# A change to a kernel

A Trainium2 kernel in Tile. Each change is traced through the code before it is run; then its result is given, and at the end why.

## The inputs

From the reference program:

~~~python
D_MODEL = 1024
BATCH = 1
SEQ = 256
DEPTH = 2
GRID_W = 64
CTX_LEN = 256
EPS = 1e-6
ROPE_BASE = 10000.0
MLA_HEADS = 8
MLA_NOPE = 64
MLA_ROPE = 32
MLA_V = 64
MLA_Q_RANK = 256
MLA_KV_RANK = 128
Q_BLOCK = 128
RET_HEADS = 4
RET_DK = 64
RET_DV = 128
RET_CHUNK = 128
GLA_HEADS = 4
GLA_DK = 64
GLA_DV = 128
GLA_GATE_RANK = 16
GLA_TAU = 16.0
GLA_CHUNK = 64
N_BRANCH = 3
BRANCH_W = 512
D_FF = 2816
N_EXPERTS = 8
TOP_K = 2
N_DENSE = (DEPTH + 1) // 2
N_MOE = DEPTH // 2
IN_SPLITS = (
    MLA_Q_RANK, MLA_KV_RANK, MLA_ROPE,
    RET_HEADS * RET_DK, RET_HEADS * RET_DK, RET_HEADS * RET_DV, RET_HEADS * RET_DV,
    GLA_HEADS * GLA_DK, GLA_HEADS * GLA_DK, GLA_HEADS * GLA_DV, GLA_HEADS * GLA_DV,
    2 * GLA_GATE_RANK,
    N_BRANCH * D_MODEL,
)
IN_TOTAL = sum(IN_SPLITS)
kernel_name = 'hybrid_mla_retnet_gla_moe_prefix_dit'
~~~

The reference program's inputs, by name, type and shape:

~~~text
x: float32 [1, 256, 1024]
c: float32 [1, 1024]
ctx: float32 [1, 256, 1024]
c_ctx: float32 [1024]
mod_w: float32 [2, 1024, 6144]
mod_b: float32 [2, 6144]
norm1_w: float32 [2, 1024]
norm2_w: float32 [2, 1024]
w_in: float32 [2, 1024, 6592]
mla_q_norm: float32 [2, 256]
mla_w_uq: float32 [2, 256, 768]
mla_kv_norm: float32 [2, 128]
mla_w_ukv: float32 [2, 128, 1024]
ret_decay_logit: float32 [2, 2, 4]
ret_norm_w: float32 [2, 512]
gla_w_gate: float32 [2, 2, 16, 256]
gla_b_gate: float32 [2, 2, 256]
gla_norm_w: float32 [2, 512]
w_branch: float32 [2, 3, 512, 1024]
w_out: float32 [2, 1024, 1024]
ffn_w_gate: float32 [1, 1024, 2816]
ffn_w_up: float32 [1, 1024, 2816]
ffn_w_down: float32 [1, 2816, 1024]
moe_router: float32 [1, 1024, 8]
moe_w_gate: float32 [1, 8, 1024, 2816]
moe_w_up: float32 [1, 8, 1024, 2816]
moe_w_down: float32 [1, 8, 2816, 1024]
final_norm_w: float32 [1024]
~~~

## The kernel

This version passes the check below. Parts that the changes do not touch are left out, as marked.

~~~python
from contextlib import ExitStack
import numpy as np
import concourse.bass as bass
import concourse.tile as tile
from concourse import mybir
F32 = mybir.dt.float32
F32R = mybir.dt.float32r
I32 = mybir.dt.int32
AF = mybir.ActivationFunctionType
OP = mybir.AluOpType
AX = mybir.AxisListType.X
D = 1024
KT = D // 128
CTX = 256
NT = 4
EPS = 1e-6
GRID_W = 64
IN_TOTAL = 6592
C_CQ, C_RQ, C_RK, C_RV, C_RG, C_GQ, C_GK, C_GV, C_GR, C_GZ, C_BG = (
    0, 416, 672, 928, 1440, 1952, 2208, 2464, 2976, 3488, 3520)
FF = 2816
NFT = FF // 128
NE = 8
MLA_SCALE = 96.0 ** -0.5
S1 = ((3, 2, 2), 5, 9)
S2 = ((16, 1, 1), 6, 1)
PARTS = {"S": (32,), "L": (64,), "M": (64, 32), "H": (128,), "B": (128, 32)}
KINDS = "LMSBMLMS"
SLOTS = {k: sum(v) for k, v in PARTS.items()}
OVER = "H"
GROUPS = [(0, 8), (8, 8), (16, 6)]
UNITS = [(p, g) for ps in ((0,), (1,), (2, 3), (4,), (5,), (6,), (7,)) for g in range(3) for p in ps]
AHEAD = 2
MODS = 16
GLUE = 100000
PACE = 2.05, 1.7, 1.65
def _constants():
# ... lines 38 to 40 left out
    def put(name, a):
        a = np.asarray(a, f).reshape(128, -1)
        off[name] = (sum(c.shape[1] for c in cols), a.shape[1])
        cols.append(a)
    put("ident", np.eye(128))
    def angles(pos, half):
        inv = (f(10000.0) ** (-np.arange(half, dtype=f) / f(half))).astype(f)
        ang = pos.astype(f)[:, None] * inv[None, :]
        return np.cos(ang).astype(f), np.sin(ang).astype(f)
# ... lines 50 to 53 left out
        cc, sc = angles(pos % GRID_W, 8)
# ... lines 55 to 68 left out
    same = (s_ // 64) == blk
    def rng(lo, hi):
        return ((s_ > lo) & (s_ <= hi)).astype(f)
# ... lines 72 to 74 left out
    def rng2(lo, hi):
        return ((s_ >= lo) & (s_ < hi)).astype(f)
    c = blk * 64 + 32
    bwd = [rng2(i_, 128), rng2(0, i_), rng2(i_, c) - rng2(c, i_),
           np.where(i_ < 64, rng2(i_, 64), rng2(64, i_))]
    put("gm0", np.concatenate(fwd, 1) / 16.0)
    put("gm1", np.concatenate(bwd, 1) / 16.0)
    put("mfb", np.concatenate([np.where(same, (i_ >= s_), 1.0), same & (i_ <= s_)], 1))
    put("upper", s_ < i_)
    put("iota", np.broadcast_to(1 + np.arange(128), (128, 128)))
    put("iota64", np.broadcast_to(65 + np.arange(128) % 32, (128, 128)))
    put("iota128", np.broadcast_to(129 + np.arange(128) % 32, (128, 128)))
    e = np.arange(8)
    put("place", np.broadcast_to(e, (128, 8)))
    put("tie", np.broadcast_to(7 - np.arange(7), (128, 7)))
    rank = np.empty(7)
    rank[sorted(range(7), key=lambda j: -SLOTS[KINDS[j + 1]])] = np.arange(7)
    put("rankat", np.broadcast_to(rank, (128, 7)))
    put("cap", np.broadcast_to([SLOTS[c] for c in KINDS], (128, 8)))
    put("elt", np.broadcast_to((e[None, :] < e[:, None]).reshape(1, 64), (128, 64)))
    return np.ascontiguousarray(np.concatenate(cols, 1)), off
CST, COFF = _constants()
class Cols:
    def __init__(s, t, c0):
        s.t, s.c0 = t, c0
    def __getitem__(s, i):
        p, n, c = i
        return s.t[p, n, c.start - s.c0:(512 if c.stop is None else c.stop) - s.c0]
class Kern:
    def __init__(s, tc, A, out):
        s.tc, s.nc, s.A, s.out = tc, tc.nc, A, out
        s.n = 0
        s.nw, s.every = 0, 0
        s.wq = None
        s.queue, s.last_mm = [], None
    def t(s, pool, shape, dt=F32, tag=None, bufs=None):
        s.n += 1
        kw = {} if bufs is None else {"bufs": bufs}
        return pool.tile(list(shape), dt, name=f"{tag}_{s.n}", tag=tag, **kw)
    def ps(s, tag):
        return s.t(s.pp, [128, 512], F32, tag, s.psb[tag])
    def cst(s, name, shape=None):
        return s.cm[name]
    def consts(s, pool, names):
        o0 = COFF[names[0]][0]
        o1 = sum(COFF[names[-1]])
        c = s.t(pool, [128, o1 - o0], F32, "c_" + names[0], 1)
        s.nc.gpsimd.dma_start(c, s.A["cst"][:, o0:o1])
        for n in names:
            o, w = COFF[n]
            s.cm[n] = c[:, o - o0:o - o0 + w]
    def region(s, name, **kw):
        return s.tc.tile_pool(name=f"{name}{s.n}", bufs=1, reuse_waits="tile", **kw)
    def load(s, out, in_):
        s.last = s.nc.sync.dma_start(out, in_).ins
    def copy(s, eng, out, in_):
        if eng == "a":
            s.nc.scalar.copy(out, in_)
        else:
            s.nc.vector.tensor_copy(out, in_)
    def split(s, hi, lo, src):
        h = s.nc.scalar.copy(hi, src)
        l = s.nc.vector.tensor_tensor(lo, src, hi.bitcast(F32), OP.subtract)
        return h.ins, l.ins
    def weight(s, src, scale=None, more=None):
        a, b0 = src.shape[1], src.shape[2]
        b = b0 + (0 if more is None else more.shape[2])
        hi = s.t(s.ring, [128, a, b], F32R, "wh", s.rb[1])
        lo = s.t(s.ring, [128, a, b], F32R, "wl", s.rb[2])
        st = -(-a // s.rp)
        for k in range(0, a, st):
            n = min(st, a - k)
            raw = s.t(s.ring, [128, n, b], F32, "raw", s.rb[0])
            s.load(raw[:, :, :b0], src[:, k:k + n])
            if more is not None:
                s.load(raw[:, :, b0:], more[:, k:k + n])
            if scale is None:
                s.split(hi[:, k:k + n], lo[:, k:k + n], raw)
            else:
                for j in range(n):
                    f = scale[:, k + j:k + j + 1]
                    s.nc.scalar.mul(hi[:, k + j], raw[:, j], f)
                    s.nc.vector.scalar_tensor_tensor(lo[:, k + j], raw[:, j], f, hi[:, k + j].bitcast(F32),
                                                     OP.mult, OP.subtract)
        return hi, lo
    def mm3(s, ps, l, r, first, last):
        m = s.nc.tensor.matmul
        m(ps, l[0], r[0], start=first, stop=False)
        m(ps, l[0], r[1], start=False, stop=False)
        s.last_mm = m(ps, l[1], r[0], start=False, stop=last).ins
    def mmw(s, ps, items, first, last, wleft):
        m = s.nc.tensor.matmul
        ops = []
        for l, r in items:
            ops.append((l[0], r[0]))
            ops.append((l[0], r[1]) if wleft else (l[1], r[0]))
        for l, r in items:
            ops.append((l[1], r[0]) if wleft else (l[0], r[1]))
        for i, (l, r) in enumerate(ops):
            s.last_mm = m(ps, l, r, start=first and i == 0, stop=last and i == len(ops) - 1).ins
    def later(s, n, f):
        s.queue.append([n, f])
    def step(s):
        for e in s.queue:
            e[0] -= 1
        s.flush(0)
    def flush(s, n=99):
        due = [f for k, f in s.queue if k <= n]
        s.queue = [e for e in s.queue if e[0] > n]
        for f in due:
            with s.tc.issue_after(s.last_mm):
                f()
    def side_by_side(s, ops):
        last = None
        for args, kw in ops:
            with ExitStack() as es:
                if last is not None:
                    es.enter_context(s.tc.issue_after(last))
                    es.enter_context(s.tc.high_priority(offset=GLUE))
                last = s.nc.tensor.matmul(*args, **kw).ins
    def rsqrt(s, out, v, n):
        s.nc.vector.tensor_scalar(v, v, EPS, None, OP.add)
        s.nc.gpsimd.tensor_tensor(out, v, s.mhalf[:, :n], OP.pow)
    def small(s, n, tag="sm"):
        return s.t(s.cp, [128, n], F32, f"{tag}{n}", 6)
    def start(s):
        nc, A = s.nc, s.A
        cp = s.cp
        s.cm = {}
        s.consts(cp, ["ident", "sel2"])
        s.ident = s.cst("ident")
        s.vrow = {}
        s.nrow = 0
        s.vcol = cp.tile([128, 72], F32, name="vcol")
        s.vectors(nc.scalar, ("c", "c_ctx"))
        th = s.t(s.sb, [128, 512], F32, "th", 4)[:, :16]
        nc.scalar.activation(th, s.vcol[:, 0:16], AF.Tanh, scale=0.5)
        nc.vector.scalar_tensor_tensor(th, th, 1.0, s.vcol[:, 0:16], OP.add, OP.mult)
        s.cond = cp.tile([128, KT, 2], F32, name="cond")
# ... lines 214 to 217 left out
        s.mhalf = cp.tile([128, 8], F32, name="mhalf")
        nc.gpsimd.memset(s.mhalf, -0.5)
        s.one = cp.tile([128, 1], F32, name="one")
        nc.gpsimd.memset(s.one, 1.0)
        s.vectors(nc.scalar, ("norm1_w", "norm2_w"))
    def vectors(s, q, names):
        nc = s.nc
        rows = s.t(s.sb, [128, 128], F32, "t2", s.nt2)
        r0 = s.nrow
        for name in names:
# ... lines 228 to 240 left out
    def head_norms(s):
        s.vectors(s.nc.gpsimd, ("mla_q_norm", "mla_kv_norm", "ret_norm_w", "gla_norm_w"))
        s.hn = s.cp.tile([128, 16], F32, name="hn")
        r0 = s.vrow["ret_norm_w"][0]
        s.nc.vector.tensor_scalar(s.hn, s.vcol[:, r0:r0 + 16], 0.5, None, OP.mult)
    def vc(s, name, l, per):
        r = s.vrow[name][0] + l * per
        return s.vcol[:, r:r + per]
    def mod_start(s):
        nc = s.nc
        rows = s.t(s.sb, [96, 128], F32, "t2", s.nt2)
        nc.scalar.dma_start(rows, s.A["mod_b"].rearrange("l (r p) -> (l r) p", p=128))
        ps = s.ps("tr")
        nc.tensor.transpose(ps[:, :96], rows, s.ident[:96, :96])
        s.bcol = s.cp.tile([128, 2, 48], F32, name="bcol")
        nc.vector.tensor_copy(s.bcol, ps[:, :96].rearrange("p (l r) -> p l r", l=2))
        s.modc = [s.cp.tile([128, 48, 2], F32, name=f"modc{l}") for l in range(2)]
        nc.gpsimd.memset(s.modc[1], 0.0)
        s.mdone, s.mchain, s.mrun = (0, 0), s.mod_chain(), True
    def mod_load(s, raw, l, c, n):
        s.load(raw, s.A["mod_w"][l].rearrange("(k p) c -> p k c", p=128)[:, :, c * 128:(c + n) * 128])
        return l, c, n, raw
    def mod_mm(s, l, c, n, raw):
        nc = s.nc
        ps = s.ps("mm")
        w = n * 128
        for k in range(KT):
            j = 32 * (k % 4)
            nc.tensor.matmul(ps[j:j + 32, :w], s.cond32[:, k, :], raw[:, k, :], start=(k < 4), stop=(k >= 4))
        part = s.t(s.sb, [128, 512], F32, "t2", s.nt2)
        nc.scalar.copy(part[:, :w], ps[:, :w])
        return l, c, n, part
    def mod_fin(s, l, c, n, part):
        nc = s.nc
        pt = s.ps("mm")
        for b in range(n):
            nc.tensor.matmul(pt[:, 2 * b:2 * b + 2], part[:, b * 128:(b + 1) * 128], s.cst("sel2"),
                             start=True, stop=True)
        nc.vector.tensor_tensor(s.modc[l][:, c:c + n, :], pt[:, :2 * n].rearrange("p (b s) -> p b s", b=n),
                                s.bcol[:, l, c:c + n].unsqueeze(2).to_broadcast([128, n, 2]), OP.add)
    def mod_chain(s):
        nc = s.nc
        def load(l, c, q):
            raw = s.t(s.sb, [128, 2, 512], F32, "mraw", 1)
            s.load(raw, s.A["mod_w"][l].rearrange("(k p) c -> p k c", p=128)[:, 2 * q:2 * q + 2, c * 128:c * 128 + 512])
            return raw
        def sums(acc, raw, q, m):
            for j in range(2):
                k = 2 * q + j
                for st in range(m):
                    f = s.cond[:, k, st:st + 1]
                    if k == 0:
                        nc.scalar.mul(acc[:, st], raw[:, j], f)
                    else:
                        nc.vector.scalar_tensor_tensor(acc[:, st], raw[:, j], f, acc[:, st], OP.mult, OP.add)
        def rows(acc, m):
            ps = s.ps("mm")
            w = m * 128
            for b in range(4):
                nc.tensor.matmul(ps[32 * b:32 * b + 32, :w], s.one.to_broadcast([128, 32]), acc[:, :, b * 128:(b + 1) * 128],
                                 start=True, stop=True)
            part = s.t(s.sb, [128, 512], F32, "t2", s.nt2)
            nc.scalar.copy(part[:, :w], ps[:, :w])
            return part
        def cols(l, c, part, m):
            pt = s.ps("mm")
            for st in range(m):
                nc.tensor.transpose(pt[:, st * 128:(st + 1) * 128], part[:, st * 128:(st + 1) * 128], s.ident)
            nc.vector.tensor_tensor(s.modc[l][:, c:c + 4, :m],
                                    pt[:, :m * 128].rearrange("p (s b r) -> p b s r", s=m, r=32)[:, :, :, 0],
                                    s.bcol[:, l, c:c + 4].unsqueeze(2).to_broadcast([128, 4, m]), OP.add)
            s.mdone = (l, c + 4)
        todo = [(l, c) for l in range(2) for c in range(0, 48, 4) if (l, c) >= (0, 16)]
        raw = load(*todo[0], 0)
        fin = None
        for i, (l, c) in enumerate(todo):
            m = 1 if (l, c) >= (1, 16) else 2
            yield
# ... lines 319 to 335 left out
    def tick(s):
        s.nw += 1
        if s.every and s.nw // s.every > (s.nw - 1) // s.every:
            s.trickle()
    def trickle(s):
        if s.mrun and next(s.mchain, "end") == "end":
            s.mrun = False
    def mod_until(s, l, c):
        while s.mdone < (l, c):
            next(s.mchain)
    def mod_scale(s, l, part, w, out=None, k0=0, k1=KT):
        out = s.t(s.cp, [128, KT, 2], F32, "cola", 2) if out is None else out
        n = k1 - k0
        s.nc.vector.scalar_tensor_tensor(out[:, k0:k1], s.modc[l][:, part * 8 + k0:part * 8 + k1], 1.0,
                                         w[:, k0:k1].unsqueeze(2).to_broadcast([128, n, 2]), OP.add, OP.mult)
        return out
    def mod_shift(s, l, part):
        return s.modc[l][:, part * 8:part * 8 + 8]
    def mod_rows(s, l, part, k, f=1.0, pool=None):
        nc = s.nc
        g = s.t(pool or s.rg, [128, 1024], F32, f"grow{k}", 1)
        for j in range(2):
            ps = s.ps("sc")
            for b in range(4):
                i = part * 8 + j * 4 + b
                nc.tensor.matmul(ps[:, b * 128:(b + 1) * 128], s.modc[l][:, i, k:k + 1].to_broadcast([128, 128]),
                                 s.ident, start=True, stop=True)
            nc.scalar.mul(g[:, j * 512:(j + 1) * 512], ps, f)
        return g
    def norm_xn(s, x, out):
        nc = s.nc
        v, r = s.small(1), s.small(1)
        nc.scalar.activation(out, x, AF.Square, scale=1.0 / 32.0, accum_out=v)
        s.rsqrt(r, v, 1)
        nc.vector.tensor_scalar(out, x, r, None, OP.mult)
        return r
# ... lines 372 to 376 left out
            def tile(t, x):
                if t % 2 == 0:
                    xt = s.s8(F32, (128, 2, 1024))
                    xn[t], xn[t + 1] = xt[:, 0], xt[:, 1]
                s.norm_xn(x, xn[t])
                if t == 1:
                    N.u = s.u_tiles()
                for j, n in enumerate((n1 if t == 1 else n0) if t % 2 else ()):
                    s.later(n, lambda k=2 * j: s.u_part(N.u, xn, a, b, t < 2, k))
            @staticmethod
            def rest():
                for k in range(0, KT, 2):
                    s.u_part(N.u, xn, a, b, 0, k)
        return N
    def u_tiles(s):
        return s.t(s.sb, [128, KT, 512], F32R, "uh", 1), s.t(s.sb, [128, KT, 512], F32R, "ul", 1)
# ... lines 393 to 423 left out
    def nat(s, chunks, n, act, tiles, evac):
        jobs = []
        for t in tiles:
            a, b = n(t) if callable(n) else (0, n)
            def items(c, t=t, a=a, b=b):
                hi, lo, k0, nk = c
                sl = slice(t * 128, (t + 1) * 128)
                return [((act[0][:, k0 + k, sl], act[1][:, k0 + k, sl]), (hi[:, k, a:b], lo[:, k, a:b]))
                        for k in range(nk)]
            jobs.append((lambda ps, a=a, b=b: ps[:, a:b], items, False, lambda ps, t=t: evac(t, ps)))
        s.pairs(chunks, jobs)
    def cols(s, chunks, act, c0, evac):
        jobs = []
        for m in range(4):
            a = c0(m) if callable(c0) else c0
            def items(c, m=m, a=a):
                hi, lo, k0, nk = c
                sl = slice(m * 128, (m + 1) * 128)
                return [((hi[:, k, sl], lo[:, k, sl]), (act[0][:, k0 + k, a:512], act[1][:, k0 + k, a:512]))
                        for k in range(nk)]
            jobs.append((lambda ps, a=a: ps[:, a:], items, True, lambda ps, m=m: evac(m, ps)))
        s.pairs(chunks, jobs)
    def tra(s, chunks, m0, M, act, c0, c1, ps=None):
        ps = s.ps("mm") if ps is None else ps
        kk = sum(c[3] for c in chunks)
        i = 0
        for hi, lo, k0, nk in chunks:
            s.mmw(ps[:M, c0:c1], [((hi[:, k, m0:m0 + M], lo[:, k, m0:m0 + M]),
                                   (act[0][:, k0 + k, c0:c1], act[1][:, k0 + k, c0:c1])) for k in range(nk)],
                  i == 0, i + nk == kk, True)
            i += nk
        s.tick()
        return ps
    def wcols(s, w, c0, n, scale=None, more=None):
        K = w.shape[0] // 128
        v = w.rearrange("(k p) c -> p k c", p=128)
        step = min(K, max(1, 2048 // n))
        out = []
        for k0 in range(0, K, step):
            nk = min(step, K - k0)
            hi, lo = s.weight(v[:, k0:k0 + nk, c0:c0 + n], None if scale is None else scale[:, k0:k0 + nk],
                              more=more and v[:, k0:k0 + nk, more[0]:sum(more)])
            out.append((hi, lo, k0, nk))
        return out
    def rope(s, x, nh, w, half, cos, sin):
# ... lines 469 to 483 left out
        nc.vector.tensor_tensor(x, a, b, OP.add)
    def s8(s, dt=F32, shape=(128, 4, 512)):
        return s.t(s.sb, shape, dt, "s8", s.ns8)
    def two(s, c0, dt=F32):
        if c0:
            b = s.s8(dt, (128, 2, 4, 512 - c0))
            return [Cols(b[:, i], c0) for i in range(2)]
        return [Cols(s.s8(dt), 0) for i in range(2)]
# ... lines 492 to 497 left out
        def evac(t, ps):
            qq = t in TQ
            v, r = s.small(2), s.small(2)
            j = s.t(s.sb, [128, 512], F32, "t2", s.nt2)
            if qq:
                nc.scalar.activation(j[:, :256], ps[:, 0:256], AF.Square, scale=1.0 / 16.0, accum_out=v[:, 0:1])
            nc.scalar.activation(j[:, 256:384], ps[:, 256:384], AF.Square, scale=128.0 ** -0.5,
                                 accum_out=v[:, 1:2])
            lo = 0 if qq else 1
            s.rsqrt(r[:, lo:2], v[:, lo:2], 2 - lo)
            cn = s.t(s.sb, [128, 512], F32, "t2", s.nt2)
            if qq:
                nc.vector.tensor_scalar(cn[:, 0:256], ps[:, 0:256], r[:, 0:1], None, OP.mult)
            nc.vector.tensor_scalar(cn[:, 256:384], ps[:, 256:384], r[:, 1:2], None, OP.mult)
            both = s.t(s.sb, [128, 2, 32], F32, "kr", NT)
            kr, s.gz[t] = both[:, 0:1], both[:, 1]
            s.kr[t] = kr
            nc.scalar.copy(both.rearrange("p a b -> p (a b)"), ps[:, 384:448])
            if t >= 2:
                s.rope(kr, 1, 32, 8, s.cst("mcos")[:, (t - 2) * 32:(t - 1) * 32],
                       s.cst("msin")[:, (t - 2) * 32:(t - 1) * 32])
            def rest():
                pt = s.ps("tr")
                b0 = 0 if qq else 2
                for b in range(b0, 3):
                    nc.tensor.transpose(pt[:, b * 128:(b + 1) * 128], cn[:, b * 128:(b + 1) * 128], s.ident)
                sl = slice(t * 128, (t + 1) * 128)
                s.split(s.cqh[:, b0:3, sl], s.cql[:, b0:3, sl],
                        pt[:, b0 * 128:384].rearrange("p (b q) -> p b q", q=128))
            s.later(2, rest)
        ch = s.wcols(A["w_in"][l], 0, 416, more=(C_GZ, 32))
        s.nat(ch, 448, u, range(NT), evac)
    def mla_up(s, l, TQ):
# ... lines 531 to 534 left out
        kT = [s.s8(F32, (96, 4, 512)) for _ in range(2)]
        vv = s.s8()
        def turn(n, dst, sl):
            for g in range(2):
                pt = s.ps("tr")
                for h in range(4):
                    nc.tensor.transpose(pt[:96, h * 128:(h + 1) * 128], n[:, g * 4 + h, :], s.ident)
                s.copy("v" if g else "a", dst[g][:, :, sl], pt[:96].rearrange("p (h q) -> p h q", h=4))
        for t in range(NT):
# ... lines 544 to 546 left out
            if t in TQ:
# ... lines 548 to 559 left out
                if t >= 2:
                    s.rope(qn[:, :, 64:96], 8, 32, 8, s.cst("mcos")[:, (t - 2) * 32:(t - 1) * 32],
                           s.cst("msin")[:, (t - 2) * 32:(t - 1) * 32])
                s.later(2, lambda qn=qn, sl=sl: turn(qn, qT, sl))
            kn = s.t(s.rg, [128, 8, 96], F32, "qn", 2)
# ... lines 565 to 580 left out
    def mla_attn(s, qT, kT, vv, need_ctx):
# ... lines 582 to 585 left out
        for hp in range(4):
            po = s.ps("sc")
            for q0, nk in streams:
# ... lines 589 to 596 left out
                        ps = s.ps("sc")
# ... lines 598 to 612 left out
                s.side_by_side([((po[hh * 64:hh * 64 + 64, q0 * 128:q0 * 128 + 256],
                                  vv[:, j, (hp * 2 + hh) * 64:(hp * 2 + hh + 1) * 64], pTs[hh][:, j, :]),
                                 dict(start=(j == 0), stop=(j == nk - 1)))
                                for j in range(nk) for hh in (1, 0)])
            s.split(yh[:, hp, c0:], yl[:, hp, c0:], po[:, c0:])
        return yh, yl
    def silu_gate(s, l, c, o, u, TQ):
        nc = s.nc
        def evac(t, ps):
            th = s.t(s.sb, [128, 512], F32, "th", 4)
            nc.scalar.activation(th, ps, AF.Tanh, scale=0.5)
            nc.vector.scalar_tensor_tensor(th, th, 1.0, ps, OP.add, OP.mult)
            nc.vector.tensor_tensor(o[:, t], o[:, t], th, OP.mult)
        s.nat(s.wcols(s.A["w_in"][l], c, 512), 512, u, TQ, evac)
    def ret_in(s, l, u, TQ):
        nc, A = s.nc, s.A
        qkT = s.s8()
        def evac(t, ps):
            lo = 0 if t in TQ else 256
            x = s.t(s.sb, [128, 512], F32, "t2", s.nt2)
            s.copy("a", x[:, lo:], ps[:, lo:])
            if t >= 2:
                s.rope(x.rearrange("p (h d) -> p h d", d=64), 8, 64, 32,
                       s.cst("rcos")[:, (t - 2) * 32:(t - 1) * 32], s.cst("rsin")[:, (t - 2) * 64:(t - 1) * 64])
            def rest():
                pt = s.ps("tr")
                b0 = lo // 128
                for b in range(b0, 4):
                    nc.tensor.transpose(pt[:, b * 128:(b + 1) * 128], x[:, b * 128:(b + 1) * 128], s.ident)
                s.copy("v", qkT[:, b0:, t * 128:(t + 1) * 128], pt[:, lo:].rearrange("p (b q) -> p b q", q=128))
            s.later(3, rest)
        s.nat(s.wcols(A["w_in"][l], C_RQ, 512), lambda t: (0 if t in TQ else 256, 512), u, range(NT), evac)
        return qkT
    def ret_decay(s):
        nc = s.nc
        x = s.t(s.sb, [128, 512], F32, "t2", s.nt2)[:, :16]
        src = s.A["ret_decay_logit"].rearrange("l d h -> (l d h)").unsqueeze(0).to_broadcast([128, 16])
        nc.gpsimd.dma_start(x, src)
        e = s.t(s.sb, [128, 512], F32, "t2", s.nt2)[:, :16]
        nc.scalar.activation(e, x, AF.Abs)
        nc.scalar.activation(e, e, AF.Exp, scale=-1.0)
        nc.scalar.activation(e, e, AF.Ln, bias=1.0)
        s.lg = s.cp.tile([128, 16], F32, name="rlg")
        nc.vector.scalar_tensor_tensor(s.lg, x, 0.0, e, OP.min, OP.subtract)
        s.lgn = s.cp.tile([128, 16], F32, name="rlgn")
        nc.vector.tensor_scalar(s.lgn, s.lg, -1.0, None, OP.mult)
        s.lg256 = s.cp.tile([128, 16], F32, name="rl256")
        nc.vector.tensor_scalar(s.lg256, s.lg, 256.0, None, OP.mult)
    def ret_D(s, l, h, ctx):
        nc = s.nc
        f, b = l * 8 + h, l * 8 + 4 + h
        d = s.cst("dist")
        D = s.t(s.rg, [128, 512], F32, "D", 3)
        tmp = s.t(s.sb, [128, 512], F32, "t2", s.nt2)
        if ctx:
            nc.scalar.activation(D, d, AF.Exp, bias=s.lg256[:, f:f + 1], scale=s.lg[:, f:f + 1])
# ... lines 669 to 677 left out
    def ret_core(s, l, qkT, rv, out, need_ctx):
# ... lines 679 to 681 left out
        for h in range(4):
            pr, hh = h // 2, h % 2
            if hh == 0:
                Ams = [s.t(s.rg, [128, 6, 256], F32, "retA", 2) for _ in range(2)]
                for kts, q0, ctx, o in blocks:
                    if o != 4 or not need_ctx:
                        Ds = [s.ret_D(l, h + y, ctx) for y in range(2)]
                    pss = [s.ps("sc") for _ in range(2)]
                    s.side_by_side([((pss[y][:, j * 256:(j + 1) * 256],
                                      qkT[64 * y:64 * y + 64, 2 + pr, kt * 128:(kt + 1) * 128],
                                      qkT[64 * y:64 * y + 64, pr, q0:q0 + 256]), dict(start=True, stop=True))
                                    for j, kt in enumerate(kts) for y in (1, 0)])
                    for ps, A_, D in zip(pss, Ams, Ds):
                        nc.vector.scalar_tensor_tensor(A_[:, o:o + 2].rearrange("p a b -> p (a b)"), ps, 0.125, D,
                                                       OP.mult, OP.mult)
            Am = Ams[hh]
            O = s.ps("sc")
            for t in range(T0, NT):
                srcs = [(0, 0), (1, 1)] if t < 2 else [(2, 0), (3, 1), (4, 2), (5, 3)]
                q0 = (t % 2) * 128
                for i, (a, kt) in enumerate(srcs):
                    nc.tensor.matmul(O[:, t * 128:(t + 1) * 128], Am[:, a, q0:q0 + 128],
                                     rv[:, kt, h * 128:(h + 1) * 128], start=(i == 0), stop=(i == len(srcs) - 1))
# ... lines 705 to 716 left out
    def yT(s, y, tiles):
        nc = s.nc
        yh, yl = s.two(tiles[0] * 128, F32R)
        def turn(t):
            pt = s.ps("tr")
            for b in range(4):
                nc.tensor.transpose(pt[:, b * 128:(b + 1) * 128], y[:, t, b * 128:(b + 1) * 128], s.ident)
            sl = slice(t * 128, (t + 1) * 128)
            s.split(yh[:, :, sl], yl[:, :, sl], pt.rearrange("p (b q) -> p b q", q=128))
        for i, t in enumerate(tiles):
            s.later(2 + i, lambda t=t: turn(t))
        return yh, yl
    def gla_gate(s, l):
        nc, A = s.nc, s.A
        gzw = s.s8(F32, (33, 2, 512))
        gz, wg = gzw[:, 0], gzw[:, 1]
        nc.gpsimd.memset(gz[32:33], 1.0)
        nc.gpsimd.memset(wg, 0.0)
        for d in range(2):
            nc.gpsimd.dma_start(wg[16 * d:16 * d + 16, 256 * d:256 * d + 256], A["gla_w_gate"][l, d])
        nc.gpsimd.dma_start(wg[32:33, :], A["gla_b_gate"][l].rearrange("d c -> (d c)").unsqueeze(0))
        pt = s.ps("tr")
        for t in range(NT):
            nc.tensor.transpose(pt[:32, t * 128:(t + 1) * 128], s.gz[t], s.ident)
        s.copy("a", gz[0:32], pt[0:32])
        return gzw
    def gla_in(s, l, u, TQ, gzw):
        nc, A = s.nc, s.A
        gz, wg = gzw[:, 0], gzw[:, 1]
        c0 = TQ[0] * 128
        la, e = s.s8(), s.s8()
        for t in range(NT):
            ps = s.ps("mm")
            nc.tensor.matmul(ps, gz[:, t * 128:(t + 1) * 128], wg, start=True, stop=True)
            nc.scalar.activation(e[:, t], ps, AF.Abs)
            nc.vector.tensor_scalar(la[:, t], ps, 0.0, None, OP.min)
        nc.scalar.activation(e, e, AF.Exp, scale=-1.0)
        nc.scalar.activation(e, e, AF.Ln, bias=1.0)
        nc.vector.tensor_tensor(la, la, e, OP.subtract)
        gqk = s.s8()
        def evac(m, ps):
            if m < 2:
                nc.scalar.mul(gqk[:, m, c0:], ps[:, c0:], 0.125)
            else:
                s.copy("a", gqk[:, m], ps)
        s.cols(s.wcols(A["w_in"][l], C_GQ, 512), u, lambda m: c0 if m < 2 else 0, evac)
        gv = s.s8()
        s.nat(s.wcols(A["w_in"][l], C_GV, 512), 512, u, range(NT), lambda t, ps: s.copy("a", gv[:, t], ps))
        return la, gqk, gv
    def gla_states(s):
        S = []
        for d in range(2):
            S.append([])
            for p in range(2):
                S[d].append([])
                for v in range(2):
                    x = s.t(s.rg, [128, 256], F32, f"S{d}{p}{v}", 1)
                    s.nc.gpsimd.memset(x, 0.0)
                    S[d][p].append(x)
        return S
    def gla_core(s, la, gqk, gv, out, need_ctx):
        nc = s.nc
        S = s.gla_states()
        order = {0: [0, 1, 2, 3], 1: [1, 0, 3, 2]}
        ver = [0, 0]
        seen = [0, 0]
        pre = {}
        def prep(t, d, q_on):
            r = []
            buf = s.s8(F32, (128, 2, 5, 128))
            for p in range(2):
                pa = s.ps("sc")
                w = 512 if q_on else 256
                nc.tensor.matmul(pa[:, :w], la[:, t, d * 256 + p * 128:d * 256 + (p + 1) * 128],
                                 s.cst(f"gm{d}")[:, :w], start=True, stop=True)
                ex = s.t(s.rg, [128, 5, 128], F32, "gex", 2)
                nc.scalar.activation(ex[:, :w // 128].rearrange("p a b -> p (a b)"), pa[:, :w], AF.Exp)
                sl = slice(t * 128, (t + 1) * 128)
                q, k = gqk[:, p, sl], gqk[:, 2 + p, sl]
                dec = s.t(s.sb, [128, 1], F32, "gdec", 8)
                e = 127 if d == 0 else 0
                nc.vector.tensor_copy(dec, ex[:, 0, e:e + 1])
                kk = buf[:, p, 0:2]
                qq = off = None
                if q_on:
                    nc.scalar.activation(ex[:, 4], pa[:, 256:384], AF.Exp, scale=-1.0)
                    qq = buf[:, p, 2:4]
                    nc.vector.tensor_tensor(qq, q.unsqueeze(1).to_broadcast([128, 2, 128]), ex[:, 0:3:2], OP.mult)
                    nc.vector.tensor_tensor(kk, k.unsqueeze(1).to_broadcast([128, 2, 128]), ex[:, 1:5:3], OP.mult)
                    off = buf[:, p, 4]
                    a, b = (slice(64, 128), slice(0, 64)) if d == 0 else (slice(0, 64), slice(64, 128))
                    nc.vector.tensor_tensor(off[:, a], q[:, a], ex[:, 3, a], OP.mult)
                    nc.vector.tensor_tensor(off[:, b], k[:, b], ex[:, 3, b], OP.mult)
                else:
                    nc.vector.tensor_tensor(kk[:, 0], k, ex[:, 1], OP.mult)
                r.append((qq, kk, off, dec))
            pre[t, d] = r
        def update(t, d):
            r = pre[t, d]
            pt = s.ps("tr")
            for p in range(2):
                nc.tensor.transpose(pt[:, p * 128:(p + 1) * 128], r[p][1][:, 0], s.ident)
            kn = s.t(s.rg, [128, 256], F32, "gkn", 2)
            s.copy("a", kn, pt[:, :256])
            pd = s.ps("sc")
            for p in range(2):
                nc.tensor.matmul(pd[:, p * 256:(p + 1) * 256], kn[:, p * 128:(p + 1) * 128],
                                 gv[:, t, p * 256:(p + 1) * 256], start=True, stop=True)
            o, n = S[d], seen[d]
            for p in range(2):
                old, new = o[p][n % 2], o[p][(n + 1) % 2]
# ... lines 828 to 836 left out
        def state(d):
            return None if seen[d] == 0 else [S[d][p][seen[d] % 2] for p in range(2)]
        def output(t, sts):
            am = s.t(s.rg, [128, 4, 128], F32, "gA", 1)
            v4 = lambda x: x.rearrange("p (h q) -> p h q", h=4)
            Xs = [s.ps("sc") for g in range(2)]
# ... lines 843 to 858 left out
            s.side_by_side(ops)
            for g, X in enumerate(Xs):
                ab = s.t(s.sb, [128, 512], F32, "t2", s.nt2).rearrange("p (h q) -> p h q", h=2)
                nc.vector.tensor_tensor(ab, X.rearrange("p (h q) -> p h q", h=2),
                                        s.cst("mfb").unsqueeze(1).to_broadcast([128, 2, 256]), OP.mult)
                nc.vector.tensor_tensor(am[:, g::2], ab[:, :, 0:128], ab[:, :, 128:256], OP.add)
            O = s.ps("sc")
            for p in range(2):
# ... lines 867 to 873 left out
                for h in (2 * p, 2 * p + 1):
                    nc.tensor.matmul(O[:, h * 128:(h + 1) * 128], am[:, h], gv[:, t, h * 128:(h + 1) * 128],
                                     start=False, stop=True, skip_group_check=True)
            sq = s.t(s.sb, [128, 512], F32, "t2", s.nt2)
            nc.scalar.activation(sq, O, AF.Square, scale=128.0 ** -0.5)
            v, r = s.small(4), s.small(4)
# ... lines 880 to 908 left out
    def gates(s, l, i, half, u, c0):
        ths = []
        def evac(m, ps):
            th = s.t(s.sb, [128, 512], F32, "th", 4)
            s.nc.scalar.activation(th[:, c0:], ps[:, c0:], AF.Tanh, scale=0.5)
            ths.append(th)
        s.cols(s.wcols(s.A["w_in"][l], C_BG + i * 1024 + half * 512, 512), u, c0, evac)
        return ths
    def branch(s, l, i, half, y, u, z, c0, scale, ths):
        nc, A = s.nc, s.A
        def evac(m, ps):
            th = ths[m]
            zz = z[half][:, m, c0:]
            if i == 0:
                nc.vector.scalar_tensor_tensor(zz, th[:, c0:], 1.0, ps[:, c0:], OP.add, OP.mult)
            else:
                nc.vector.scalar_tensor_tensor(th[:, c0:], th[:, c0:], 1.0, ps[:, c0:], OP.add, OP.mult)
                nc.vector.tensor_tensor(zz, zz, th[:, c0:], OP.add)
        s.cols(s.wcols(A["w_branch"][l, i], half * 512, 512, scale), y, c0, evac)
    def zsplit(s, z, c0):
        zh, zl = [], []
        for half in range(2):
            h, lo = s.two(c0, F32R)
            for m in range(4):
                s.split(h[:, m, c0:], lo[:, m, c0:], z[half][:, m, c0:])
            zh.append(h)
            zl.append(lo)
        return zh, zl
    def gated_add(s, x, ps, g, eng=None):
        tmp = s.t(s.sb, [128, 512], F32, "t2", s.nt2)
        s.nc.vector.tensor_tensor(tmp, ps, g, OP.mult)
        (eng or s.nc.vector).tensor_tensor(x, x, tmp, OP.add)
    def out_proj(s, l, z, x, g, tiles, then=None):
        A = s.A
# ... lines 943 to 947 left out
                def items(c, t=t):
                    hi, lo, k0, nk = c
                    sl = slice(t * 128, (t + 1) * 128)
                    return [((zh[k0 // 4][:, k, sl], zl[k0 // 4][:, k, sl]), (hi[:, k], lo[:, k])) for k in range(nk)]
                def evac(ps, t=t):
                    s.gated_add(x[t][:, half * 512:(half + 1) * 512], ps,
                                g[0 if t >= 2 else 1][:, half * 512:(half + 1) * 512])
                    if half and then:
                        then(t, x[t])
                jobs.append((lambda ps: ps, items, False, evac))
            s.pairs(w, jobs)
    def ffn(s, v, x, gate, between, then):
# ... lines 960 to 962 left out
        for f0, nf in [(0, 2)] + [(f, 4) for f in range(2, NFT, 4)]:
            hh, hl = s.s8(F32R), s.s8(F32R)
            for m in range(nf):
                if m % 2 == 0:
                    G = s.wcols(wg, (f0 + m) * 128, 256)
                    U = s.wcols(wu, (f0 + m) * 128, 256)
# ... lines 969 to 974 left out
                else:
                    pg = s.tra(G, o, 128, v, 0, 512)
                    pu = s.tra(U, o, 128, v, 0, 512)
                h = s.t(s.sb, [128, 512], F32, "t2", s.nt2)
                nc.scalar.activation(h, pg, AF.Silu)
                nc.vector.tensor_tensor(h, h, pu, OP.mult)
                s.split(hh[:, m], hl[:, m], h)
            W = [s.weight(dv[:, f0:f0 + nf, half * 512:(half + 1) * 512]) for half in range(2)]
            if f0 == 0:
# ... lines 984 to 998 left out
    def router(s):
        nc = s.nc
        s.bl = s.cp.tile([128, NE], F32, name="bl")
        ps = s.ps("mm")
        for k in range(KT):
            nc.tensor.matmul(ps[:, :NE], s.mb[:, k, 0:1].to_broadcast([128, 128]), s.rw[:, k], start=(k == 0),
                             stop=(k == KT - 1))
        nc.vector.tensor_copy(s.bl, ps[:, :NE])
        nc.vector.tensor_tensor(s.rw, s.rw, s.ma[:, :, 0:1].to_broadcast([128, KT, NE]), OP.mult)
# ... lines 1008 to 1011 left out
            s.lt, s.rr = s.ps("sc"), []
# ... lines 1013 to 1023 left out
        nc.scalar.activation(s.s8(F32, (128, 1024)), x, AF.Square, scale=1.0 / 32.0, accum_out=v)
        s.rsqrt(r, v, 1)
        s.rr.append(r)
    def route(s, x):
        nc, A = s.nc, s.A
        def norm(i):
            nc.scalar.mul(s.xs[i], x[2 + i], s.rr[i])
# ... lines 1031 to 1034 left out
        L = s.t(s.rg, [128, 2, NE], F32, "lg", 1)
# ... lines 1036 to 1055 left out
        pp = s.ps("sc")
        nc.tensor.matmul(pp[:, 0:16], s.cst("upper"), sel.rearrange("p i e -> p (i e)"), start=True, stop=False)
        nc.tensor.matmul(pp[:, 8:16], s.ones, sel[:, 0], start=False, stop=True)
        pc = s.ps("sc")
# ... lines 1060 to 1074 left out
    def order(s):
        nc = s.nc
        V, N = s.V, NE - 1
        with s.tc.issue_after(s.last_oh):
            nc.vector.tensor_copy(V[:, 4], s.pc[:, 0:8])
        W = s.W = s.t(s.hp, [128, 6, NE], F32, "W", 1)
        nc.vector.tensor_copy(W[:, :, 0], V[:, :, N])
        key, rank = s.small(8), s.small(8)
        at = s.t(s.rg, [128, N, N], F32, "at", 2)
# ... lines 1084 to 1087 left out
        at = s.t(s.rg, [128, N, N], F32, "at", 2)
# ... lines 1089 to 1099 left out
    def background(s):
        if s.bg and next(s.bg[0], "end") == "end":
            s.bg.pop(0)
    def finish(s):
        while s.bg:
            s.background()
    def onehots(s, part, n, first, pos, gate):
# ... lines 1107 to 1110 left out
        OHT = part["oht"] = s.t(s.rg, [128, 256], F32, f"oht{n}", {32: 4, 64: 2, 128: 1}[n])
        part["gs"] = s.t(s.rg, [128, 1], F32, f"gs{n}", 4)
        OH = part["oh"] = [s.t(s.rg, [128, 128], F32, "oh", 4) for i in range(2)]
# ... lines 1114 to 1151 left out
    def dispatch(s, st, pos, gate, kind):
        parts = st["parts"] = []
        first = 0
        for n in PARTS[kind]:
            part = dict(n=n)
            parts.append(part)
            yield from s.onehots(part, n, first, pos, gate)
            yield from s.gather(part, n)
            first += n
        st["ready"] = True
    def moe_weights(s, units, kinds, expert):
        prev, w = None, {}
        def down(wd, f0, nf):
            for f in range(f0, f0 + nf, 2):
                yield wd[:, f:f + 2]
# ... lines 1167 to 1182 left out
    def ahead(s):
        while len(s.wq) <= AHEAD:
            src = next(s.wgen, None)
            if src is None:
                break
            raw = s.t(s.ring, [128, src.shape[1], src.shape[2]], F32, "raw", s.rb[0])
            s.load(raw, src)
            s.wq.append(raw)
        return s.wq.pop(0)
    def gate_up(s, st, f0, nf):
        return (s.full_gate_up if st["parts"][0]["n"] == 128 else s.few_gate_up)(st, f0, nf)
    def few_gate_up(s, st, f0, nf):
# ... lines 1195 to 1209 left out
        for ps in pss:
            h.append([])
            for x in ps:
                t = s.t(s.sb, [128, 512], F32, "t2", s.nt2)
                s.copy("av"[eng], t[:, :w], x[:, :w])
                eng = 1 - eng
                h[-1].append(t)
        return st, f0, nf, h
    def full_gate_up(s, st, f0, nf):
# ... lines 1219 to 1224 left out
        for w in range(2):
            pss = [s.ps("mm"), s.ps("mm")]
            px = [s.ps("mm") for _ in more]
            for k0 in range(0, KT, 2):
# ... lines 1229 to 1238 left out
                if k0 % 4:
                    s.background()
            for i, (ps, r, e) in enumerate([(ps, 128, e - a) for ps, (a, e) in zip(pss, cut)] + [(ps, v, 256) for ps in px]):
                if w == 0:
                    h.append(s.t(s.sb, [128, 512], F32, "t2", s.nt2))
                    nc.scalar.activation(h[i][:r, :e], ps[:r, :e], AF.Silu)
                else:
                    nc.vector.tensor_tensor(h[i][:r, :e], h[i][:r, :e], ps[:r, :e], OP.mult)
        return st, f0, nf, h
    def hidden(s, st, f0, nf, h):
        nc = s.nc
        hbs = []
        if st["parts"][0]["n"] == 128:
            hb = s.t(s.rg, [128, 8, 128], F32, "hb128", 1)
            for b, f in enumerate(range(0, nf, 4)):
                c = min(4, nf - f)
                pt = s.ps("tr")
# ... lines 1256 to 1270 left out
        for part, hp in zip(st["parts"], h):
            n = part["n"]
            hb = s.t(s.rg, [128, 8, n], F32, f"hb{n}", 1)
            for b, x in enumerate(hp):
                pt = s.ps("tr")
                for m in range(mh):
                    nc.tensor.transpose(pt[:, m * 128:(m + 1) * 128], x[:, m * 128:(m + 1) * 128], s.ident)
                pv = pt[:, :mh * 128].rearrange("p (m c) -> p m c", c=128)
                t = s.t(s.sb, [128, 512], F32, "t2", s.nt2)[:, :256].rearrange("p (m c) -> p m c", m=4)
                nc.scalar.activation(t[:, :mh], pv[:, :, 0:64], AF.Silu)
                if n == 64:
# ... lines 1282 to 1288 left out
    def weighed(s, part, ps, out):
        for half in range(2):
            r, c = slice(64 * half, 64 * half + 64), slice(512 * half, 512 * half + 512)
            s.nc.vector.scalar_tensor_tensor(out[r], ps[r], part["gs"][r], s.gr[r, c], OP.mult, OP.mult)
        part["y"] = out
# ... lines 1294 to 1340 left out
    def combine(s, st):
        nc = s.nc
        for i in range(2):
            sl = slice(i * 128, (i + 1) * 128)
            pss = [s.ps("tr"), s.ps("tr")]
            for q, part in enumerate(st["parts"]):
                for half, ps in enumerate(pss):
                    r = slice(64 * half, 64 * half + 64)
                    kw = dict(start=(q == 0), stop=(q == len(st["parts"]) - 1))
                    if part["n"] == 128:
                        nc.tensor.matmul(ps, part["oht"][:, sl], part["y"][half], **kw)
                    else:
                        nc.tensor.matmul(ps, part["oht"][r, sl], part["y"][r], **kw)
            for half, ps in enumerate(pss):
                x = s.acc[i][:, half * 512:(half + 1) * 512]
                nc.vector.tensor_tensor(x, x, ps, OP.add)
            yield
    def last_norm(s):
        fw = s.t(s.ring, [128, 2, 1024], F32, "raw", s.rb[0])[:, 0]
        s.nc.scalar.dma_start(fw, s.A["final_norm_w"].unsqueeze(0).to_broadcast([128, 1024]))
        return fw
    def final(s, fw):
# ... lines 1363 to 1365 left out
        for i in range(2):
            v, m, r = s.small(2), s.small(1), s.small(1)
            for half in range(2):
                j = s.t(s.sb, [128, 512], F32, "t2", s.nt2)
                nc.scalar.activation(j, s.acc[i][:, half * 512:(half + 1) * 512], AF.Square, scale=1.0 / 32.0,
                                     accum_out=v[:, half:half + 1])
# ... lines 1372 to 1380 left out
                if not i:
                    nc.sync.dma_start(s.out[0, :128, :], ot[:, 0])
    def layer(s, l, u, TQ):
        c0 = TQ[0] * 128
        need_ctx = l == 0
        with s.region("mla") as s.rg:
            s.consts(s.rg, ["mcos", "msin"])
            s.mla_in(l, u, TQ)
            q, k, v = s.mla_up(l, TQ)
            y = s.mla_attn(q, k, v, need_ctx)
        def half(i, h, g=None):
            s.branch(l, i, h, y, u, z, c0, (None, s.hn[:, l * 4:l * 4 + 4], s.hn[:, 8 + l * 4:8 + l * 4 + 4])[i],
                     g or s.gates(l, i, h, u, c0))
        g = s.gates(l, 0, 0, u, c0)
        rv = s.s8()
        s.nat(s.wcols(s.A["w_in"][l], C_RV, 512), 512, u, range(NT), lambda t, ps: s.copy("a", rv[:, t], ps))
        qkT = s.ret_in(l, u, TQ)
        z = s.two(c0)
        half(0, 0, g)
        half(0, 1)
        gzw = s.gla_gate(l)
        if l == 0:
            s.ret_decay()
        with s.region("ret") as s.rg:
            s.consts(s.rg, ["dist"])
            o = s.s8()
            with s.tc.high_priority(offset=-70):
                s.ret_core(l, qkT, rv, o, need_ctx)
        s.silu_gate(l, C_RG, o, u, TQ)
        la, gqk, gv = s.gla_in(l, u, TQ, gzw)
        y = s.yT(o, TQ)
        g = s.gates(l, 1, 0, u, c0)
        half(1, 0, g)
        if need_ctx:
            half(1, 1)
        with s.region("gla") as s.rg:
            s.consts(s.rg, ["gm0", "gm1", "mfb"])
            o = s.s8()
            with s.tc.high_priority(offset=100):
                s.gla_core(la, gqk, gv, o, need_ctx)
        if not need_ctx:
            half(1, 1)
        s.silu_gate(l, C_GR, o, u, TQ)
        y = s.yT(o, TQ)
        g = s.gates(l, 2, 0, u, c0)
        half(2, 0, g)
        half(2, 1)
        return s.zsplit(z, c0)
    def run(s):
        tc, nc, A = s.tc, s.nc, s.A
        es = ExitStack()
        s.cp = es.enter_context(tc.tile_pool(name="const", bufs=1))
        s.es = es
        with es, ExitStack() as s.pes:
            s.banks(mm=3, tr=2, sc=3)
            s.phase1()
            s.phase2()
    def banks(s, **n):
        s.pes.close()
        s.psb = n
        s.pp = s.pes.enter_context(s.tc.tile_pool(name=f"ps{s.n}", bufs=1, space=bass.MemoryType.PSUM,
                                                  reuse_waits="tile"))
    def pools(s, name, rb, nt2, ns8):
        es = ExitStack()
        def pool(n):
            return es.enter_context(s.tc.tile_pool(name=n + name, bufs=1, reuse_waits="tile"))
        if name == "1":
            s.sb, s.ring = pool("sb"), pool("ring")
        else:
            s.ring, s.sb = pool("ring"), pool("sb")
        s.rb, s.nt2, s.ns8, s.rp = rb, nt2, ns8, 2 if name == "1" else 1
        return es
    def phase1(s):
        nc, A = s.nc, s.A
        with s.pools("1", *S1):
# ... lines 1456 to 1463 left out
            for c in range(0, KT + 4, 2):
                if c < KT:
                    new = [s.mod_mm(*s.mod_load(s.s8(F32, (128, KT, 256)), 0, p + c, 2)) for p in (0, 8)]
                if 2 <= c <= KT:
                    for x in pend:
# ... lines 1469 to 1475 left out
            s.rw = s.cp.tile([128, KT, NE], F32, name="rw")
            nc.gpsimd.dma_start(s.rw, A["moe_router"][0].rearrange("(k p) e -> p k e", p=128))
            s.every = PACE[0]
            with s.region("mod") as s.mp:
                with s.tc.issue_after(s.last):
                    s.consts(s.cp, ["rcos", "rsin"])
                    z = s.layer(0, u, list(range(NT)))
                s.xp = s.es.enter_context(s.tc.tile_pool(name="xres", bufs=1, side="right", reuse_waits="tile"))
                with s.region("ffn") as s.rg:
# ... lines 1485 to 1493 left out
                    def gate():
                        s.mod_until(0, 48)
                        return [s.mod_rows(0, 5, k) for k in range(2)]
                    def then(t, xt):
                        if t == 0:
                            s.mod_until(1, MODS)
                            a = s.mod_scale(1, 1, s.vc("norm1_w", 1, 8))
                            s.nn = s.norms(a, s.mod_shift(1, 0), (2, 2, 3, 3), (2, 2, 3, 3))
                        s.nn.tile(t, xt)
                    s.ffn(n.u, x, gate, n.rest, then)
                    u = s.nn.u
            with s.region("mod") as s.mp:
# ... lines 1506 to 1508 left out
                s.hq = s.es.enter_context(s.tc.tile_pool(name="route", bufs=1, side="right", reuse_waits="tile"))
                s.consts(s.hq, ["upper", "iota", "iota64", "iota128", "place", "tie", "rankat", "cap", "elt"])
                s.ones = s.t(s.hq, [128, 128], F32, "ones", 1)
                nc.gpsimd.memset(s.ones, 1.0)
                with s.region("out") as s.rg:
# ... lines 1514 to 1517 left out
                    s.router()
                    s.gr = s.mod_rows(1, 5, 0, pool=s.hq)
                    s.out_proj(1, z, x, g, [2, 3], s.logits)
        s.x, s.every = x, 0
    def phase2(s):
        nc, A = s.nc, s.A
        x = s.x
        with s.region("hold", side="right") as s.hp:
            s.moe(x)
    def load_ctx(s, x):
        xt = s.s8(F32, (128, 2, 1024))
        s.load(xt, s.A["ctx"][0].rearrange("(t p) c -> p t c", p=128))
        x[0], x[1] = xt[:, 0], xt[:, 1]
    def load_x(s, pool=None):
        x = {}
        s.load_ctx(x)
        xt = s.s8(F32, (128, 2, 1024)) if pool is None else s.t(pool, [128, 2, 1024], F32, "xres", 1)
        s.load(xt, s.A["x"][0].rearrange("(t p) c -> p t c", p=128))
        x[2], x[3] = xt[:, 0], xt[:, 1]
        return x
    def norm_all(s, x, tiles):
        xn = {}
        for t in tiles:
            if t % 2 == 0:
                xt = s.s8(F32, (128, 2, 1024))
            xn[t] = xt[:, t % 2]
            s.norm_xn(x[t], xn[t])
        return xn
    def moe(s, x):
# ... lines 1547 to 1550 left out
        with s.pools("2", *S2), s.region("moe") as s.rg:
            s.route(x)
            sts, first = {}, {}
            for i, (p, g) in reversed(list(enumerate(UNITS))):
                first[p] = i
            def start(p):
                sts[p] = {}
                W, c = (s.V, NE - 1) if p == 0 else (s.W, p)
                s.bg.append(s.dispatch(sts[p], W[:, 2:4, c:c + 1], W[:, 0:2, c:c + 1], KINDS[p]))
# ... lines 1560 to 1567 left out
            with s.tc.manual_schedule(engines={mybir.EngineType.PE}):
                for i, (p, g) in enumerate(UNITS):
                    for q in range(1, NE):
                        if max(first[q] - 2, 0) == i:
# ... lines 1572 to 1586 left out
        W = s.W
        nc.vector.tensor_tensor(W[:, 4], W[:, 4], s.cst("cap"), OP.subtract)
        nc.vector.tensor_scalar(W[:, 4], W[:, 4], 0.0, None, OP.max)
        nc.vector.tensor_tensor(W[:, 2:4], W[:, 2:4], s.cst("cap").unsqueeze(1).to_broadcast([128, 2, NE]),
                                OP.subtract)
        over = s.t(s.hp, [128, 1], F32, "over", 1)
# ... lines 1593 to 1597 left out
        def value(i, hi, why):
            return nc.values_load(ci[0:1, i, 0:1], min_val=0, max_val=hi, skip_runtime_bounds_check_because=why)
# ... lines 1600 to 1625 left out
_INS = ['x', 'c', 'ctx', 'c_ctx', 'mod_w', 'mod_b', 'norm1_w', 'norm2_w', 'w_in', 'mla_q_norm', 'mla_w_uq',
# ... lines 1627 to 1629 left out
def kernel(**inputs):
# ... lines 1631 to 1634 left out
    for name in _INS + ["cst"]:
        a = CST if name == "cst" else np.ascontiguousarray(inputs[name])
        if name == "c":
            a = a.reshape(-1)
        arrays[f"in_{name}_dram"] = a
        A[name] = nc.dram_tensor(f"in_{name}_dram", a.shape, mybir.dt.from_np(a.dtype), kind="ExternalInput").ap()
    out = nc.dram_tensor("out_0_dram", (1, 256, 1024), F32, kind="ExternalOutput").ap()
# ... lines 1642 to 1646 left out
~~~

## The check

Each version is built for the chip and then run in the instruction-level simulator with its race detector on. The run must end, and the outputs must be finite and agree with the reference within bounds. A version can fail by a data race, a semaphore race, a deadlock, NaN or inf, wrong values, a read of memory that it has not written, or a refusal by the build. The simulator fills memory that was never written with NaN and refuses most reads of bytes that still belong to an earlier tile. Tile gives a tile its slot at its first write; tiles of one tag take their slots in the order in which the code first writes them, while other ready work may be reordered; a deadlock over slots is found when the kernel is built.

## Change 1, to the kernel above

~~~diff
--- before.py
+++ after.py
@@ -115,10 +115,10 @@
         return s.t(s.pp, [128, 512], F32, tag, s.psb[tag])
     def cst(s, name, shape=None):
         return s.cm[name]
-    def consts(s, pool, names):
+    def consts(s, pool, names, dt=F32):
         o0 = COFF[names[0]][0]
         o1 = sum(COFF[names[-1]])
-        c = s.t(pool, [128, o1 - o0], F32, "c_" + names[0], 1)
+        c = s.t(pool, [128, o1 - o0], dt, "c_" + names[0], 1)
         s.nc.gpsimd.dma_start(c, s.A["cst"][:, o0:o1])
         for n in names:
             o, w = COFF[n]
@@ -753,6 +753,9 @@
         nc.scalar.activation(e, e, AF.Exp, scale=-1.0)
         nc.scalar.activation(e, e, AF.Ln, bias=1.0)
         nc.vector.tensor_tensor(la, la, e, OP.subtract)
+        la2 = s.s8(F32R), s.s8(F32R)
+        s.split(*la2, la)
+        la = la2
         gqk = s.s8()
         def evac(m, ps):
             if m < 2:
@@ -787,8 +790,9 @@
             for p in range(2):
                 pa = s.ps("sc")
                 w = 512 if q_on else 256
-                nc.tensor.matmul(pa[:, :w], la[:, t, d * 256 + p * 128:d * 256 + (p + 1) * 128],
-                                 s.cst(f"gm{d}")[:, :w], start=True, stop=True)
+                for i, x in enumerate(la):
+                    nc.tensor.matmul(pa[:, :w], x[:, t, d * 256 + p * 128:d * 256 + (p + 1) * 128],
+                                     s.cst(f"gm{d}")[:, :w], start=(i == 0), stop=(i == 1))
                 ex = s.t(s.rg, [128, 5, 128], F32, "gex", 2)
                 nc.scalar.activation(ex[:, :w // 128].rearrange("p a b -> p (a b)"), pa[:, :w], AF.Exp)
                 sl = slice(t * 128, (t + 1) * 128)
@@ -1414,7 +1418,8 @@
         if need_ctx:
             half(1, 1)
         with s.region("gla") as s.rg:
-            s.consts(s.rg, ["gm0", "gm1", "mfb"])
+            s.consts(s.rg, ["gm0", "gm1"], F32R)
+            s.consts(s.rg, ["mfb"])
             o = s.s8()
             with s.tc.high_priority(offset=100):
                 s.gla_core(la, gqk, gv, o, need_ctx)
~~~

### Trace

1. The diff, hunk by hunk.
 - `consts` gains `dt=F32`. It sets the dtype of the one tile with tag `"c_" + names[0]`, which is filled by a gpsimd DMA.
 - `gla_in` adds two `s8` tiles, `la2 = s.s8(F32R), s.s8(F32R)`, splits `la` into them, and returns the pair in place of `la`.
 - `prep` replaces one matmul into `pa[:, :w]` (tag `sc`) by two, with `start=(i == 0), stop=(i == 1)`.
 - `layer` splits one constants tile (gm0, gm1, mfb) into an F32R tile `c_gm0` and an F32 tile `c_mfb`.

2. The constants. `put` writes gm0, gm1 and mfb one after another, 512 + 512 + 256 columns. `COFF[names[0]][0]` to `sum(COFF[names[-1]])` gives 1024 columns, then 256, and the total is unchanged. Each name enters `s.cm` as a slice of its own tile, before `gla_core` reads it. Does the F32R destination break the DMA? The Trainium skill's DMA page says a float32r destination always casts, and that a cast during DMA needs the GpSimd path. The line is `s.nc.gpsimd.dma_start(c, ...)`, so the path is the right one. The mask entries are small values divided by 16, so rounding costs nothing.

3. The split. `s.split(*la2, la)` writes hi by `nc.scalar.copy(hi, src)` and lo by `tensor_tensor(lo, src, hi.bitcast(F32), OP.subtract)`. All three are [128,4,512] in SBUF, starting at partition 0. `la` is fully written by the preceding subtract over all four tiles. `la2[0]` is written before lo reads it, and both before `prep` reads them. Legal and ordered.

4. The matmuls. In `prep`, both operands are F32R: `x[:, t, ...]` is [128,128] and gm is [128,w], with w = 512 or 256. The output is at most 512 fp32, one bank. The first matmul starts the group and the second stops it, on the same columns, with no other group in that bank. hi + lo sums to `la` to nearly fp32. Values are sound.

5. Slots of tag `s8`. `S1 = ((3, 2, 2), 5, 9)` gives `ns8` = 9 in phase 1. A [128,4,512] tile takes 8 KiB, and every `s8` call shares these nine. `u` uses tags `uh` and `ul`, outside the count.
 Layer 0, c0 = 0, inside `gla_in`: z holds 2 (`two(0)`), gzw 1, the retention output 1, la 1, e 1, `la2` 2. That is 8. `gqk` makes 9. `gv` follows once gzw, e or la is freed; all three have their last reader before it (matmuls, subtract, split). So `gla_in` itself gets through.

6. `y = s.yT(o, TQ)` takes two more. Live then: z 2, o 1, la2 2, gqk 1, gv 1, y 2 = 9. This fits exactly. The turns free the retention output, and `half(1, 0)` with `half(1, 1)` free y, as `need_ctx` is true.

7. Entering `gla_core` in layer 0, live until its later part: z 2 (accumulated again by branch 2), la2 2 and gqk 1 (read by every `prep`), gv 1 (read by updates and outputs). That is 6. The new `o` is a seventh from its first write, at the first output. Before the change these numbers were 5 and 6. Each `prep(t, d)` also takes one `s8` tile, `buf`, kept through `pre[t, d]` for `update` and `output`. Is there room?

8. How many `buf` must be live together? The loop over the chunks is left out, but the printed lines limit it. `order = {0: [0, 1, 2, 3], 1: [1, 0, 3, 2]}`. For the pair of tiles 2 and 3, output of tile 2 needs `pre[2,0]`, `pre[2,1]` and the backward state after `update(3, 1)`. Output of tile 3 needs `pre[3,0]`, `pre[3,1]` and the forward state after `update(2, 0)`. If tile 2 comes first, `pre[2,0]`, `pre[2,1]` and the retained `pre[3,1]` are live together. If tile 3 comes first, `pre[3,0]`, `pre[3,1]` and the retained `pre[2,0]` are. Three is the least for a pair unless `prep` is repeated, and nothing printed repeats it.

9. First pair, tiles 0 and 1. Six fixed plus three buffers is 9. `o` can take the slot of a buffer released by the first output, so the three-at-a-time order just gets through. If the loop prepares all four before the first output, 6 + 4 = 10 exceeds 9. The old code had 5 + 4 = 9 there.

10. Second pair, tiles 2 and 3. Fixed: z 2, la2 2, gqk 1, gv 1, o 1 = 7. Two slots remain and three buffers are needed, so 10 against 9. Old code: 6 + 3 = 9, exactly full.
 Can something be freed first? z is needed until `zsplit`, gv by the outputs, `o` by `silu_gate`. la2 and gqk wait for the fourth `prep`. With an output between the third and fourth prep, the fourth comes after an output which needs the third buffer, and the third buffer waits for a slot held by la2. That is a cycle.
 Could the fourth prep's matmuls run ahead and release la2? Only if no output stands between them, as the three `sc` banks are first written in code order and an output takes all three, which it holds while it waits for the third buffer. That is the all-four order, which already lacks a slot in step 9, where la2 is still needed for tiles 2 and 3.

11. Layer 1 as a cross-check: z takes one slot (`512 - c0` form), y one, still held because `half(1, 1)` comes after `gla_core`, then la2 2, gqk, gv and o. That is 7 again, so two are left for tiles 2 and 3. The same shortage recurs.

12. Remaining places. PSUM tags are unchanged. SBUF growth is none: `la2` adds no slot to the pool, and the constants total the same.

13. Forecast. The dtype, DMA, matmul grouping and values hold. The fault lies in the nine `s8` slots: one more long-lived tile across `gla_core` leaves two slots where the bidirectional pair needs three. The hidden loop decides at which pair it stops, but both natural orders run into it. The scheduler should find the cycle over slots while building.

Verdict before the run: it deadlocks (chance of passing: 12 in 100).

### Result

The version deadlocked.

~~~text
DeadlockException: Deadlock detected!
Tile s8_771_3727 (needed by I-3736, InstTensorTensor from kernel.py::808) is waiting for a slot of tag 's8' of pool 'sb1' (bufs=9); all of that tag's slots are held by s8_452_1883, s8_453_1884, s8_579_2623, s8_580_2624, s8_581_2627, s8_599_2770, s8_684_3408, s8_751_3653, s8_761_3690.
Tile sc_788_3795 (needed by I-3796, InstMatmult from kernel.py::794) is waiting for a slot of tag 'sc' of pool 'ps0' (bufs=3); all of that tag's slots are held by sc_779_3753, sc_780_3754, sc_783_3777.
Tile th_842_4158 (needed by I-4159, InstActivation from kernel.py::917) is waiting for a slot of tag 'th' of pool 'sb1' (bufs=4); all of that tag's slots are held by th_818_3984, th_819_4000, th_834_4077, th_836_4098.
Tile wh_862_4282 (needed by I-4286, InstTensorCopy from kernel.py::136) is waiting for a slot of tag 'wh' of pool 'ring1' (bufs=2); all of that tag's slots are held by wh_846_4181, wh_858_4272.
Tile raw_879_4420 (needed by I-4421, InstDMACopy from kernel.py::129) is waiting for a slot of tag 'raw' of pool 'ring1' (bufs=3); all of that tag's slots are held by raw_864_4284, raw_865_4288, raw_878_4414.
Tile mraw_887_4498 (needed by I-4499, InstDMACopy from kernel.py::129) is waiting for a slot of tag 'mraw' of pool 'sb1' (bufs=1); all of that tag's slots are held by mraw_875_4410.
Tile macc_886_4493 (needed by I-4494, InstActivation from kernel.py::293) is waiting for a slot of tag 'macc' of pool 'mod74' (bufs=1); all of that tag's slots are held by macc_852_4225.
If the tiles on a line above must be live at the same time, raise bufs= for their tag or give some of them another tag.
  line 1647, in kernel: with tile.TileContext(nc) as tc:
~~~

## Trying a fix

Step 10 found it. In `sb1`, seven slots, likely z, `la2` (`s8_579`, `s8_580`), gqk, gv and o, plus buffers `s8_751` and `s8_761`, fill bufs=9, so `s8_771` waits. A repair must return one `s8` slot; splitting inside `prep` does so without enlarging the pool.

~~~diff
--- before.py
+++ after.py
@@ -754,7 +754,4 @@
         nc.scalar.activation(e, e, AF.Ln, bias=1.0)
         nc.vector.tensor_tensor(la, la, e, OP.subtract)
-        la2 = s.s8(F32R), s.s8(F32R)
-        s.split(*la2, la)
-        la = la2
         gqk = s.s8()
         def evac(m, ps):
@@ -791,7 +788,8 @@
                 pa = s.ps("sc")
                 w = 512 if q_on else 256
-                for i, x in enumerate(la):
-                    nc.tensor.matmul(pa[:, :w], x[:, t, d * 256 + p * 128:d * 256 + (p + 1) * 128],
-                                     s.cst(f"gm{d}")[:, :w], start=(i == 0), stop=(i == 1))
+                hl = s.t(s.sb, [128, 2, 128], F32R, "t2", s.nt2)
+                s.split(hl[:, 0], hl[:, 1], la[:, t, d * 256 + p * 128:d * 256 + (p + 1) * 128])
+                for i in range(2):
+                    nc.tensor.matmul(pa[:, :w], hl[:, i], s.cst(f"gm{d}")[:, :w], start=(i == 0), stop=(i == 1))
                 ex = s.t(s.rg, [128, 5, 128], F32, "gex", 2)
                 nc.scalar.activation(ex[:, :w // 128].rearrange("p a b -> p (a b)"), pa[:, :w], AF.Exp)
~~~

With one `la` tile, six `s8` tiles stay fixed for the second pair and three buffers fit in nine, as before the change. Each `prep` half adds a 1 KiB tile under `t2`, whose slots are 2 KiB, so space does not grow. It is released by its two matmuls, so five slots should suffice. The risk is a cycle with `t2` tiles in left-out lines, or a numerical fault that the deadlock hid; both seem small. Chance of passing: 88 in 100.

The patched version passed the check.

The run confirms that the version builds and agrees with the reference once `la` stays one tile; it was not run on a chip. The patch cures the fault: it lowers the `s8` demand and keeps the F32R matmuls and masks. It gives up splitting `la` once ahead of `gla_core`: each half of `prep` now splits its own part before its matmuls. That five `t2` slots suffice is borne out; naming the holders rested on tile numbers and is marked likely.

## Why change 1 failed

The rule that decides it comes from the message: a new tile waits while all slots of its tag are held, and the build stops when no holder can be released. The nine slots come from `S1 = ((3, 2, 2), 5, 9)`. Before the change a single long-lived `la` left room for the three buffers of the second pair, 6 + 3, with no slot to spare.

On a chip. The build stops while the instructions are being ordered, so no program exists and nothing reaches a chip.

The trace in hindsight. One step is false, step 11. In layer 1 `gla_in` writes q only from `c0` on (`gqk[:, m, c0:]`), so tiles 0 and 1 likely have no output, and `o` is first written at the first output of the pair 2 and 3. Until then six long-lived tiles are held, the three buffers fit, and `o` can take the slot of a buffer which that output releases, as in step 9. On this count the shortage does not recur in layer 1. Step 10 decided it and holds.

Steps 8 to 10 had to reason around the left-out loop of `gla_core`. The result settles their doubt: the tile numbers fit three preps, then an output, then the fourth `prep`, and the stop likely falls on the second pair, since `o` already holds a slot. The all-four order of step 9 did not occur there. The build got through steps 5 and 6.

Layer 1 was not reached in the build that deadlocked. The patched version keeps a single `la`, so its count there before `o` is written is 5 + 3.

To carry over. When a change turns one long-lived tile of a shared tag into a pair, count at the fullest point every tile of that tag still awaiting a reader, plus the working buffers that must be live together, against its `bufs`. Check whether the last reader of the new tiles stands behind work that needs one of those buffers.
